# A change to a kernel

A Trainium2 kernel in raw Bass for eight cores. Each change is traced through the code before it is run; then its result is given, and at the end why.

## The inputs

From the reference program:

~~~python
D_MODEL = 2048
BATCH = 8
SEQ = 2048
DEPTH = 1
DEC_BATCH = 128
DEC_SEQ = 8
D_CONV = D_MODEL // 2
CONV_W = 3
HEAD_DIM = 64
D_ATTN = D_MODEL // 2
N_HEADS = D_ATTN // HEAD_DIM
N_KV_HEADS = N_HEADS // 4
GROUP = N_HEADS // N_KV_HEADS
D_KV = N_KV_HEADS * HEAD_DIM
WINDOW = 128
BLOCK = WINDOW
LN_EPS = 1e-5
ALPHA = (2 * DEPTH) ** 0.25
BETA = (8 * DEPTH) ** -0.25
NEG = -1e30
SPLIT_SIZES = (D_CONV, D_CONV, D_CONV, D_CONV, D_ATTN, D_KV, D_KV, D_ATTN, D_MODEL, D_MODEL)
D_IN_TOTAL = sum(SPLIT_SIZES)
SPLIT_OFFSETS = tuple(int(o) for o in np.cumsum(SPLIT_SIZES)[:-1])
def setup_inputs(seed: int = 0) -> dict:
    key = jax.random.key(seed)
    ks = jax.random.split(key, 16)
    f32 = jnp.float32
    col_scale = jnp.asarray(np.concatenate([
        np.full(D_CONV, 1.0), np.full(D_CONV, 1.0), np.full(D_CONV, BETA), np.full(D_CONV, 1.0),
        np.full(D_ATTN, 1.0), np.full(D_KV, 1.0), np.full(D_KV, BETA), np.full(D_ATTN, 1.0),
        np.full(D_MODEL, 1.0), np.full(D_MODEL, 1.0)]).astype(np.float32))
    x_prompt = jax.random.normal(ks[0], (BATCH, SEQ, D_MODEL), f32)
    x_sample = jax.random.normal(ks[1], (DEC_BATCH, DEC_SEQ, D_MODEL), f32)
    cache_k = jax.random.normal(ks[2], (DEPTH, DEC_BATCH, WINDOW, N_KV_HEADS, HEAD_DIM), f32)
    cache_v = jax.random.normal(ks[3], (DEPTH, DEC_BATCH, WINDOW, N_KV_HEADS, HEAD_DIM), f32) * BETA
    state_conv = jax.random.normal(ks[4], (DEPTH, DEC_BATCH, CONV_W - 1, D_CONV), f32) * BETA
    w_in = jax.random.normal(ks[5], (DEPTH, D_MODEL, D_IN_TOTAL), f32) * (D_MODEL ** -0.5) * col_scale
    conv_w = jax.random.normal(ks[6], (DEPTH, CONV_W, D_CONV), f32) * (CONV_W ** -0.5)
    attn_sinks = jax.random.normal(ks[7], (DEPTH, N_HEADS), f32) * 0.5
    w_conv_out = jax.random.normal(ks[8], (DEPTH, D_CONV, D_MODEL), f32) * (D_CONV ** -0.5) * BETA
    w_attn_out = jax.random.normal(ks[9], (DEPTH, D_ATTN, D_MODEL), f32) * (D_ATTN ** -0.5) * BETA
    w_out = jax.random.normal(ks[10], (DEPTH, D_MODEL, D_MODEL), f32) * (D_MODEL ** -0.5) * BETA
    ln_g = 1.0 + 0.02 * jax.random.normal(ks[11], (DEPTH, D_MODEL), f32)
    ln_b = 0.02 * jax.random.normal(ks[12], (DEPTH, D_MODEL), f32)
    return {"x_prompt": x_prompt, "x_sample": x_sample, "cache_k": cache_k, "cache_v": cache_v,
            "state_conv": state_conv, "w_in": w_in, "conv_w": conv_w, "attn_sinks": attn_sinks,
            "w_conv_out": w_conv_out, "w_attn_out": w_attn_out, "w_out": w_out,
            "ln_g": ln_g, "ln_b": ln_b}
~~~

## The kernel

This version passes the check below. Parts that the changes do not touch are left out, as marked.

~~~python
import numpy as np
from contextlib import ExitStack
import concourse.bass as bass
import concourse.mybir as mybir
from concourse.bass_utils import run_bass_kernel_spmd
F32, BF16 = mybir.dt.float32, mybir.dt.bfloat16
AF = mybir.ActivationFunctionType
ALU = mybir.AluOpType
D = 2048; DC = 1024; NH = 16; NKV = 4; HD = 64; WIN = 128
NCORES = 8; SEQ = 2048; NSEQ = 16; DS = 8
NTOK = SEQ + NSEQ * DS
ALPHA2 = 2.0 * float(2.0 ** 0.25)
LN_EPS4 = 4e-5
NEGBIG = -1e30
CUTS = [(0, 512), (512, 512), (1024, 512), (1536, 384), (1920, 256)]
NCUT = 5
TILES_OF = [range(0, 4), range(4, 8), range(8, 12), range(12, 15), range(15, 17)]
CUT_OF = [t // 4 if t < 12 else 3 if t < 15 else 4 for t in range(17)]
SLOPES = [2.0 ** (-8.0 * (h + 1) / NH) for h in range(NH)]
NRING = 8
HALVES = [(0, 1), (2, 3, 4)]
UNITS = [(0, j, rp) for j in range(2) for rp in range(2)] + [(16, j, sp) for j in range(2) for sp in range(2)] + \
        [(t, j, rp) for t in range(1, 16) for j in range(2) for rp in range(2)]
def head(j, half, r):
    return 4 * (2 * j + half) + r
GROUP = [("k", 0, 1), ("k", 1, 1), ("q", 0, 1), ("q", 1, 1)]
def work_order():
    w = [("setup",)]
    w += [("k", 0, 0), ("k", 1, 0), ("q", 0, 0), ("q", 1, 0), ("group",)] + GROUP
    w += [("q", b, n) for b in range(2, 8) for n in range(2)]
    w += [("v", t) for n in range(2) for t in TILES_OF[n]]
    for n in range(2, NCUT):
        w += [("k", j, n) for j in range(2)]
        w += [("v", t) for t in TILES_OF[n]]
        w += [("q", b, n) for b in range(8)]
    w += [("qs", j) for j in range(2)]
    nu, g = len(UNITS), 0
    def unit(k):
        return UNITS[k] if 0 <= k < nu else None
    for c in range(8):
        for n in range(NCUT):
            for part in range(4):
                w += [("c", c, n, part)]
                if part == 0:
                    w += [("cg", c, n)]
                if part == 1:
                    w += [("cu", c, n)]
                if part == 3:
                    w += [("ce", c, n)]
                k = g // 2
                if g % 2 == 0:
                    w += [("n", unit(k - 1)), ("pt", unit(k - 1))] if unit(k - 1) else []
                    w += [("s", unit(k))] if unit(k) else []
                    w += [("pv", unit(k - 3))] if unit(k - 3) else []
                g += 1
    assert (g // 2) - 3 >= nu
    w += [("z", b, n) for b in range(8) for n in range(NCUT)]
    w += [("d", e, n) for half in HALVES for e in range(16) for n in half]
    w += [("e", t, nb) for t in range(8) for nb in range(2)]
    prev = None
    for t in range(17):
        for nb in range(2 if t < 8 else 0, 4):
            w += [("e", t, nb)]
            if nb == (2 if t < 8 else 0) and prev is not None:
                w += [("lb", prev)]
        w += [("la", t)]
        prev = t
    w += [("last", q) for q in range(4)]
    return w
def ordinals(work):
    n, out = {}, {}
    for it in work:
        n[it[0]] = n.get(it[0], 0) + 1
        out[it] = n[it[0]]
    return out
def build_nc():
    nc = bass.Bass("TRN2", target_bir_lowering=False, dynamic_dma_scratch_size=8192)
    def din(name, shape):
        return nc.dram_tensor(name, list(shape), F32, kind="ExternalInput").ap()
    def dout(name, shape):
        return nc.dram_tensor(name, list(shape), F32, kind="ExternalOutput").ap()
    x_d = din("x", [NTOK, D])
# ... lines 83 to 97 left out
    ss_d = din("nslope", [128, 4])
    y_d = dout("y", [NTOK, D])
    ko_d = dout("ko", [128, 512])
    vo_d = dout("vo", [2, 128, 256])
    cst_d = dout("cst", [128, 8 * 34])
    ks_d = dout("ks", [NSEQ, WIN - DS, 256])
    vs_d = dout("vs", [NSEQ, WIN - DS, 256])
    WORK = work_order()
    ORD = ordinals(WORK)
    with ExitStack() as es:
        def sb(name, shape, dt):
            return es.enter_context(nc.sbuf_tensor(name, list(shape), dt))
        def sem(name):
            return es.enter_context(nc.semaphore(name))
        XT = sb("XT", [128, 16 * NTOK], BF16)
        YC = sb("YC", [128, 8 * NTOK], BF16)
        QA = sb("QA", [128, 8 * NTOK], BF16)
        KV = sb("KV", [128, 2 * NTOK + 17 * 256], BF16)
        RING = sb("RING", [128, NRING, 2048], BF16)
        negd = sb("negd", [128, 256], BF16)
        TABS = sb("TABS", [128, 1024], BF16)
        nsnk = sb("nsnk", [128, 16], F32)
        nsnks = sb("nsnks", [128, 8], F32)
        nslope = sb("nslope_sb", [128, 4], F32)
        qscale = sb("qscale_sb", [128, 8], F32)
        cwt = sb("cwt", [128, 8, 3], F32)
        csall = sb("csall", [128, 8, 34], F32)
        us = sb("us", [128, NSEQ, 10], F32)
        nm = sb("nm", [128, 2, 4], F32)
        den = sb("den", [128, 2, 4], F32)
        rden = sb("rden", [128, 2, 4], F32)
        SCR = sb("SCR", [128, 6180], F32)
        ps = es.enter_context(nc.psum_tensor("ps", [128, 8, 512], F32))
        qT = QA[:, :].rearrange("p (k t) -> p k t", k=8)
        ycT = YC[:, :].rearrange("p (k t) -> p k t", k=8)
        wq = YC[:, 0:8 * 2048].rearrange("p (b k j) -> p b k j", b=8, k=16)
        kout = YC[:, 16384:17408].bitcast(F32).rearrange("p (j t) -> p j t", j=2)
        kcT = YC[:, 4352:8448].rearrange("p (j s t) -> p j s t", j=2, s=NSEQ)
        vc = YC[:, 8704:12800].rearrange("p (s e) -> p s e", s=NSEQ)
        qs = YC[:, 13056:14080].rearrange("p (j s r t) -> p j s r t", j=2, s=NSEQ, r=4)
        qsf = YC[:, 13056:14080].rearrange("p (j c) -> p j c", j=2)
        kT = KV[:, 0:2 * NTOK].rearrange("p (j t) -> p j t", j=2)
        vT = KV[:, 2 * NTOK:].rearrange("p (t e) -> p t e", t=17)
        tbuf = [SCR[:, 0:1040].rearrange("p (i s) -> p i s", i=4), SCR[:, 1040:2080].rearrange("p (i s) -> p i s", i=4)]
        Pn = [b_.rearrange("p (i s) -> p i s", i=4) for b_ in (SCR[:, 2080:2592].bitcast(BF16), YC[:, 15232:16256])]
        PTs = [b_.rearrange("p (c s) -> p c s", c=8) for b_ in (SCR[:, 2592:3104].bitcast(BF16), SCR[:, 3104:3616].bitcast(BF16), YC[:, 16256:17280])]
        ubuf2 = [SCR[:, 3616 + 514 * i:4130 + 514 * i] for i in range(2)]
        ubuf = [b_[:, 2:514] for b_ in ubuf2]
        gcs = SCR[:, 4644:5156]
        szb = [SCR[:, 5156:5668], gcs]
        t1b = SCR[:, 5668:6180]
        vout = gcs.rearrange("p (i e) -> p i e", i=2)
        tabs = TABS[:, :].rearrange("p (a s) -> p a s", a=4)
        dga = [SCR[:, 512 * i:512 * (i + 1)] for i in range(4)]
        mg = {0: KV[:, 0:8192], 1: SCR[:, 2048:6144].bitcast(BF16), 2: XT[:, 0:8192], 3: XT[:, 8192:14336]}
        mg = {n: mg[n].rearrange("p (k t) -> p k t", k=16) for n in mg}
        YCf = YC[:, :].bitcast(F32).rearrange("p (k t) -> p k t", k=8)
        QAf = QA[:, :].bitcast(F32).rearrange("p (k t) -> p k t", k=8)
        wo0 = qT[:, :, 0:1024]
        wo1 = RING[:, 4:8, :].rearrange("p s (k j) -> p s k j", k=4)
        wo23 = XT[:, 16384:32768].rearrange("p (b k j) -> p b k j", b=2, k=16)
        pre01 = [YCf[:, :, 512:1024], QAf[:, :, 512:1024]]
        pre23 = [XT[:, 14336:16384].bitcast(F32), XT[:, 32768:34816].bitcast(F32)]
        gvec = YCf[:, :, 256:512]
        bvec = SCR[:, 0:2048]
        yt = [RING[:, 2 * i:2 * i + 2, :].rearrange("p s e -> p (s e)").bitcast(F32) for i in range(2)]
        TABSf = TABS[:, :].bitcast(F32)
        stat = TABSf[:, 0:408].rearrange("p (t c s) -> p t c s", t=17, c=4)
        mv = TABSf[:, 408:442].rearrange("p (t s) -> p t s", t=17)
        nmean = TABSf[:, 442:459]
        rs = TABSf[:, 459:476]
        nmr = TABSf[:, 476:493]
        def merged(n, kc):
            if n == 4:
                return ycT[:, kc // 2, (kc % 2) * 256:(kc % 2) * 256 + 256]
            return mg[n][:, kc, :]
        def pre(t, nb):
            return pre01[nb][:, t % 8, :] if nb < 2 else pre23[t % 2][:, (nb - 2) * 512:(nb - 1) * 512]
        def xcut(n):
            o, w = CUTS[n]
            return XT[:, 16 * o:16 * (o + w)].rearrange("p (k t) -> p k t", k=16)
        def bank(b):
            return ps[:, b, :]
        def bankb(b):
            return ps[:, b, :].bitcast(BF16)
        def slot(i):
            return RING[:, i % NRING, :].rearrange("p (k j) -> p k j", k=16)
        d_qs = sem("d_qs"); d_const = sem("d_const"); d_tab = sem("d_tab")
        d_xq = [[sem("d_xq%d_%d" % (n, q)) for q in range(4)] for n in range(2)]
        d_x = {n: sem("d_x%d" % n) for n in range(2, NCUT)}
        d_q = [sem("d_q%d" % i) for i in range(8)]
        d_w = [sem("d_w%d" % i) for i in range(NRING)]
        d_cache = sem("d_cache"); d_keep = sem("d_keep"); d_ko = sem("d_ko"); d_vo = sem("d_vo"); d_cst = sem("d_cst")
        d_wo = [sem("d_wo0"), None, sem("d_wo2"), sem("d_wo3")]
        d_gb = sem("d_gb")
        d_x01 = [sem("d_x01_%d" % i) for i in range(8)]
        d_x23 = [sem("d_x23_0"), sem("d_x23_1")]
        d_y = [sem("d_y0"), sem("d_y1")]
        p_k = sem("p_k"); p_v = sem("p_v"); p_q = sem("p_q"); p_c = sem("p_c"); p_z = sem("p_z"); p_d = sem("p_d")
        p_e = sem("p_e")
        p_s = sem("p_s"); d_pt = [sem("d_pt%d" % i) for i in range(3)]; p_pv = sem("p_pv")
        a_k = sem("a_k"); a_v = sem("a_v"); a_q = sem("a_q"); v_q = sem("v_q"); v_ko = sem("v_ko"); v_vo = sem("v_vo")
        v_neg = sem("v_neg"); v_qs = sem("v_qs")
        v_sk = sem("v_sk"); v_t = sem("v_t"); a_e = sem("a_e"); v_rd = sem("v_rd"); v_n = sem("v_n"); a_pv = sem("a_pv")
        a_cg = sem("a_cg"); v_cc = sem("v_cc"); v_cu = sem("v_cu"); a_cz = sem("a_cz"); v_t1 = sem("v_t1"); v_s1 = sem("v_s1"); v_s2 = sem("v_s2")
        v_t2 = sem("v_t2"); v_t3 = sem("v_t3"); v_ce = sem("v_ce"); a_cs = sem("a_cs")
        a_z = sem("a_z"); v_z1 = sem("v_z1"); v_z = sem("v_z")
        a_dc = sem("a_dc"); a_da = sem("a_da"); v_dc = sem("v_dc"); v_da = sem("v_da"); v_d = sem("v_d")
        v_e = sem("v_e"); v_b = sem("v_b")
        v_ag = sem("v_ag"); v_nm = sem("v_nm"); a_ln = sem("a_ln"); a_rs = sem("a_rs"); a_nr = sem("a_nr"); a_la = sem("a_la")
        v_lg = sem("v_lg"); g_lb = sem("g_lb"); v_l1 = sem("v_l1"); v_l2 = sem("v_l2")
        RINGLOADS = [(0, p_k, ORD[("k", 0, NCUT - 1)]), (1, p_k, ORD[("k", 1, NCUT - 1)]), (2, p_v, 17), (3, p_v, 17)]
        RINGLOADS += [(12 + 4 * c + part, p_c, ORD[("c", c, NCUT - 1, part)]) for c in range(8) for part in range(4)]
        RINGLOADS += [(44 + b, p_z, ORD[("z", b, NCUT - 1)]) for b in range(8)]
        for half in HALVES:
            for e_ in range(16):
                last = 4 * (ORD[("d", e_, half[-1])] - 1)
                RINGLOADS += [(52 + 3 * e_, p_d, last + 1), (53 + 3 * e_, p_d, last + 2), (54 + 3 * e_, p_d, last + 4)]
        RINGLOADS += [(100 + i, None, 0) for i in range(4)]
        R_CONV, R_Z, R_D, R_WO = 4, 36, (44, 92), 140
        QUARTERED = range(12, 40)
        def ring_ready(e, i):
            e.wait_ge(d_w[i % NRING], 16 * sum(4 if k in QUARTERED else 1 for k in range(i % NRING, i + 1, NRING)))
        QV, q_cnt = {}, [0, 0]
        for it in WORK:
            if it[0] == "q":
                k_ = (it[1] + it[2]) % 2
                q_cnt[k_] += 1
                QV[it] = (k_, q_cnt[k_])
        UN = {u: i for i, u in enumerate(UNITS)}
        XB, r_ = {}, 0
        for it in WORK:
            if it[0] in ("k", "v", "q", "z", "e"):
                XB[it] = r_ % 8
                r_ += 1
            elif it[0] == "d":
                XB[it] = r_ % 8
                r_ += 4
        BS, BPV = (4, 5), 7
        def unit_lo(u):
            return 128 if u[0] == 0 else 0
        def prog_pe(e):
            free = {b: [] for b in range(8)}
            def take(b, *until):
                for s, val in free[b]:
                    e.wait_ge(s, val)
                free[b] = list(until)
                return b
            for it in WORK:
                kind, o_ = it[0], ORD[it]
# ... lines 248 to 265 left out
                elif kind in ("k", "q", "z"):
# ... lines 267 to 274 left out
                    elif kind == "q":
                        e.wait_ge(d_q[b_], 16)
                        wv = wq[:, b_]
                        k_, val = QV[it]
# ... lines 279 to 335 left out
                elif kind == "pv":
# ... lines 337 to 339 left out
                    P = PTs[UN[u] % 3].rearrange("p (a r b) s -> p a b r s", a=2, r=2)
                    e.wait_ge(d_pt[UN[u] % 3], 16 * (UN[u] // 3 + 1))
                    e.wait_ge(a_v, ORD[("v", t)])
                    if t < 16:
# ... lines 344 to 348 left out
                    else:
# ... lines 350 to 354 left out
                        for si in range(2):
                            for sl in range(4):
                                for half in range(2):
# ... lines 358 to 360 left out
                                    ins = e.matmul(bank(b)[hs, c0:c0 + 32], lhsT=vc[:, 4 * (2 * h_ + si) + sl, g * 64:(g + 1) * 64], rhs=P[:, half, 0, si, 32 * sl:32 * sl + 32],
                                                   start=False, stop=si == 1 and sl == 3, tile_position=(0, half * 64))
                    ins.then_inc(p_pv, 1)
                elif kind == "c":
                    c, n, part = it[1:]
# ... lines 366 to 375 left out
                elif kind == "d":
                    ee, n = it[1:]
                    o, w = CUTS[n]
                    for part in range(4):
# ... lines 380 to 385 left out
                        else:
# ... lines 387 to 391 left out
                            for kc in range(8):
                                ins = e.matmul(bank(b)[:, 0:w], lhsT=slot(i)[:, 8 * (part - 2) + kc, :], rhs=src[:, kc, o:o + w], start=kc == 0, stop=kc == 7)
                        ins.then_inc(p_d, 1)
                elif kind == "e":
                    t, nb = it[1:]
# ... lines 397 to 402 left out
                    else:
                        e.wait_ge(d_wo[nb], 16)
                    e.wait_ge(v_d, ORD[("d", 15, n)])
                    for kc in range(16):
# ... lines 407 to 412 left out
                        ins = e.matmul(bank(b), lhsT=merged(n, kc)[:, off:off + 128], rhs=rhs, start=kc == 0, stop=kc == 15)
                    ins.then_inc(p_e, 1)
        def prog_act(e):
            e.wait_ge(d_qs, 16)
            for it in WORK:
                kind, o_ = it[0], ORD[it]
                if kind == "k":
                    j, n = it[1:]
                    o, w = CUTS[n]
                    e.wait_ge(p_k, o_)
                    e.activation(out=kT[:, j, o:o + w], in_=bank(XB[it])[:, 0:w], func=AF.Copy, bias=0.0, scale=1.0).then_inc(a_k, 1)
                elif kind == "v":
                    t = it[1]
                    e.wait_ge(p_v, o_)
                    e.activation(out=vT[:, t, :], in_=bank(XB[it])[:, 0:256], func=AF.Copy, bias=0.0, scale=1.0).then_inc(a_v, 1)
                elif kind == "q":
                    b_, n = it[1:]
                    if QV[it][0] == 1:
                        o, w = CUTS[n]
                        e.wait_ge(p_q, o_)
                        e.activation(out=qT[:, b_, o:o + w], in_=bank(XB[it])[:, 0:w], func=AF.Identity, bias=0.0,
                                     scale=qscale[:, b_:b_ + 1]).then_inc(a_q, 1)
                elif kind == "s":
                    u = it[1]
# ... lines 437 to 443 left out
                elif kind == "pv":
                    u = it[1]
                    t, j, h_ = u
                    e.wait_ge(p_pv, o_)
                    if t < 16:
                        e.activation(out=qT[:, 4 * j + 2 * h_:4 * j + 2 * h_ + 2, t * 128:(t + 1) * 128],
# ... lines 450 to 475 left out
                elif kind == "z":
# ... lines 477 to 481 left out
                    else:
                        e.wait_ge(v_ce, 8 * NCUT)
                    e.activation(out=szb[o_ % 2][:, 0:w], in_=bank(XB[it])[:, 0:w], func=AF.Tanh, bias=0.0, scale=0.5).then_inc(a_z, 1)
                elif kind == "d":
                    w = CUTS[it[2]][1]
                    k = 2 * (o_ % 2)
                    if o_ > 2:
                        e.wait_ge(v_d, o_ - 2)
                    e.wait_ge(p_d, 4 * (o_ - 1) + 1)
                    e.activation(out=dga[k][:, 0:w], in_=bank(XB[it])[:, 0:w], func=AF.Tanh, bias=0.0, scale=0.5).then_inc(a_dc, 1)
                    e.wait_ge(p_d, 4 * (o_ - 1) + 2)
                    e.activation(out=dga[k + 1][:, 0:w], in_=bank((XB[it] + 1) % 8)[:, 0:w], func=AF.Tanh, bias=0.0, scale=0.5).then_inc(a_da, 1)
                elif kind == "la":
                    t = it[1]
# ... lines 496 to 507 left out
                    for nb in range(2):
                        e.activation(out=yt[t % 2][:, nb * 512:(nb + 1) * 512], in_=pre(t, nb), func=AF.Identity, scale=rs[:, t:t + 1],
                                     bias=nmr[:, t:t + 1]).then_inc(a_la, 1)
                    e.activation(out=yt[t % 2][:, 1024:2048], in_=pre23[t % 2], func=AF.Identity, scale=rs[:, t:t + 1], bias=nmr[:, t:t + 1]).then_inc(a_la, 1)
        def prog_dve(e):
            e.wait_ge(d_qs, 16)
            for it in WORK:
                kind, o_ = it[0], ORD[it]
                if kind == "k":
                    j, n = it[1:]
                    if n == 4:
                        e.wait_ge(a_k, o_)
                        e.tensor_copy(out=kout[:, j, :], in_=bank(XB[it])[:, 0:256]).then_inc(v_ko, 1)
                elif kind == "v":
                    t = it[1]
                    if t >= 15:
                        e.wait_ge(a_v, o_)
                        e.tensor_copy(out=vout[:, t - 15, :], in_=bank(XB[it])[:, 0:256]).then_inc(v_vo, 1)
                elif kind == "q":
                    b_, n = it[1:]
                    if QV[it][0] == 0:
                        o, w = CUTS[n]
                        e.wait_ge(p_q, o_)
                        e.tensor_scalar(out=qT[:, b_, o:o + w], in0=bank(XB[it])[:, 0:w], scalar1=qscale[:, b_:b_ + 1], scalar2=None,
                                        op0=ALU.mult).then_inc(v_q, 1)
                elif kind == "qs":
                    j = it[1]
                    e.wait_ge(p_q, 8 * NCUT)
                    e.wait_ge(a_q, q_cnt[1])
                    e.wait_ge(v_q, q_cnt[0])
                    e.tensor_copy(out=qs[:, j], in_=qT[:, 4 * j:4 * j + 4, SEQ:NTOK].rearrange("p r (s t) -> p s r t", s=NSEQ)).then_inc(v_qs, 1)
                elif kind == "s":
                    u = it[1]
                    t, j, h_ = u
                    k, lo = UN[u] % 2, unit_lo(u)
                    if o_ == 1:
                        e.wait_ge(d_const, 16 * 5)
                        e.tensor_scalar(out=nsnk[:], in0=nsnk[:], scalar1=-1.0, scalar2=None, op0=ALU.mult).then_inc(v_neg, 1)
                        e.tensor_scalar(out=nsnks[:], in0=nsnks[:], scalar1=-1.0, scalar2=None, op0=ALU.mult).then_inc(v_neg, 1)
                        e.memset(Pn[0], 0.0).then_inc(v_neg, 1)
                        e.wait_ge(p_q, 8 * NCUT)
                        e.wait_ge(d_ko, 16)
                        e.memset(Pn[1], 0.0).then_inc(v_neg, 1)
                        e.wait_ge(v_neg, 4)
                        e.wait_ge(d_tab, 32)
                    if o_ > 2:
                        e.wait_ge(v_n, 4 * (o_ - 2))
                    sk = nsnk[:, (2 * j + h_) * 4:(2 * j + h_) * 4 + 4] if t < 16 else nsnks[:, 4 * j:4 * j + 4]
                    e.tensor_copy(out=tbuf[k][:, :, 256:257], in_=sk.rearrange("p (i o) -> p i o", o=1)).then_inc(v_sk, 1)
                    e.wait_ge(p_s, o_)
                    e.wait_ge(v_sk, o_)
                    for i in range(4):
                        half, ri = i // 2, i % 2
                        S = bank(BS[half])[:, ri * 256 + lo:ri * 256 + 256]
                        if t < 16:
                            e.tensor_tensor_reduce(out=tbuf[k][:, i, lo:256], in0=S, in1=negd[:, lo:256], scale=-SLOPES[head(j, half, 2 * h_ + ri)],
                                                   scalar=sk[:, i:i + 1], op0=ALU.add, op1=ALU.min, accum_out=nm[:, k, i:i + 1]).then_inc(v_t, 1)
                        else:
                            sq = 2 * h_ + ri
                            e.tensor_tensor_reduce(out=tbuf[k][:, i, 0:256], in0=S, in1=tabs[:, sq, :], scale=nslope[:, 2 * j + half:2 * j + half + 1],
                                                   scalar=sk[:, i:i + 1], op0=ALU.add, op1=ALU.min, accum_out=nm[:, k, i:i + 1]).then_inc(v_t, 1)
                elif kind == "n":
                    u = it[1]
                    k, lo = UN[u] % 2, unit_lo(u)
                    e.wait_ge(a_e, 4 * o_)
                    e.reciprocal(out=rden[:, k, :], in_=den[:, k, :]).then_inc(v_rd, 1)
                    e.wait_ge(v_rd, o_)
                    if o_ > 2:
                        e.wait_ge(d_pt[(UN[u] - 2) % 3], 16 * ((UN[u] - 2) // 3 + 1))
                    for i in range(4):
                        e.tensor_scalar(out=Pn[UN[u] % 2][:, i, lo:256], in0=tbuf[k][:, i, lo:256], scalar1=rden[:, k, i:i + 1], scalar2=None,
                                        op0=ALU.mult).then_inc(v_n, 1)
                elif kind == "cu":
                    c, n = it[1:]
                    w = CUTS[n][1]
                    u, up = ubuf[o_ % 2], ubuf[(o_ - 1) % 2]
                    wp = w if n < 4 else 128
                    if n == 0:
                        if c > 0:
                            e.wait_ge(a_cs, c)
# ... lines 588 to 592 left out
                    if n == 4:
# ... lines 594 to 596 left out
                        e.tensor_tensor(out=us[:, :, 2:10], in0=gcs[:, 128:256].rearrange("p (b t) -> p b t", b=NSEQ),
                                        in1=bank(1)[:, 128:256].rearrange("p (b t) -> p b t", b=NSEQ), op=ALU.mult)
                    e.tensor_tensor(out=u[:, 0:wp], in0=gcs[:, 0:wp], in1=bank(1)[:, 0:wp], op=ALU.mult).then_inc(v_cu, 1)
                elif kind == "ce":
                    c, n = it[1:]
# ... lines 602 to 608 left out
                    e.wait_ge(v_cc, ORD[("cu", c, n)])
                    for i, (tt, u0, u1, u2_) in enumerate(parts):
                        ins = e.tensor_scalar(out=tt, in0=u0, scalar1=cwt[:, c, 0:1], scalar2=None, op0=ALU.mult)
                    ins.then_inc(v_t1, 1)
                    e.wait_ge(a_cz, o_)
                    e.scalar_tensor_tensor(out=szb[0][:, 0:w], in0=szb[0][:, 0:w], scalar=1.0, in1=bank(3)[:, 0:w], op0=ALU.add, op1=ALU.mult).then_inc(v_s1, 1)
                    e.wait_ge(v_t1, o_)
                    for i, (tt, u0, u1, u2_) in enumerate(parts):
                        ins = e.scalar_tensor_tensor(out=tt, in0=u1, scalar=cwt[:, c, 1:2], in1=tt, op0=ALU.mult, op1=ALU.add)
                    ins.then_inc(v_t2, 1)
                    e.wait_ge(v_s1, o_)
                    e.tensor_tensor(out=szb[0][:, 0:w], in0=szb[0][:, 0:w], in1=bank(2)[:, 0:w], op=ALU.mult).then_inc(v_s2, 1)
                    e.wait_ge(v_t2, o_)
                    for i, (tt, u0, u1, u2_) in enumerate(parts):
                        ins = e.scalar_tensor_tensor(out=tt, in0=u2_, scalar=cwt[:, c, 2:3], in1=tt, op0=ALU.mult, op1=ALU.add)
                    ins.then_inc(v_t3, 1)
                    e.wait_ge(v_t3, o_)
                    e.wait_ge(v_s2, o_)
                    if c == 7 and n == 0:
                        e.wait_ge(p_pv, len(UNITS))
                    e.scalar_tensor_tensor(out=ycT[:, c, o:o + w], in0=t1b[:, 0:w], scalar=0.5, in1=szb[0][:, 0:w], op0=ALU.mult, op1=ALU.mult).then_inc(v_ce, 1)
                elif kind == "z":
                    b_, n = it[1:]
                    o, w = CUTS[n]
                    sz = szb[o_ % 2][:, 0:w]
                    e.wait_ge(a_z, o_)
                    e.scalar_tensor_tensor(out=sz, in0=sz, scalar=1.0, in1=bank(XB[it])[:, 0:w], op0=ALU.add, op1=ALU.mult).then_inc(v_z1, 1)
                    e.wait_ge(v_z1, o_)
                    e.wait_ge(a_pv, len(UNITS))
                    e.scalar_tensor_tensor(out=qT[:, b_, o:o + w], in0=sz, scalar=0.5, in1=qT[:, b_, o:o + w], op0=ALU.mult, op1=ALU.mult).then_inc(v_z, 1)
                elif kind == "d":
                    ee, n = it[1:]
                    o, w = CUTS[n]
                    k = 2 * (o_ % 2)
                    e.wait_ge(a_dc, o_)
                    e.wait_ge(p_d, 4 * (o_ - 1) + 3)
                    e.scalar_tensor_tensor(out=dga[k][:, 0:w], in0=dga[k][:, 0:w], scalar=1.0, in1=bank((XB[it] + 2) % 8)[:, 0:w], op0=ALU.add,
                                           op1=ALU.mult).then_inc(v_dc, 1)
                    e.wait_ge(a_da, o_)
                    e.wait_ge(p_d, 4 * o_)
                    e.scalar_tensor_tensor(out=dga[k + 1][:, 0:w], in0=dga[k + 1][:, 0:w], scalar=1.0, in1=bank((XB[it] + 3) % 8)[:, 0:w], op0=ALU.add,
                                           op1=ALU.mult).then_inc(v_da, 1)
                    e.wait_ge(v_dc, o_)
                    e.wait_ge(v_da, o_)
                    e.tensor_tensor(out=merged(n, ee), in0=dga[k][:, 0:w], in1=dga[k + 1][:, 0:w], op=ALU.add).then_inc(v_d, 1)
                elif kind == "e":
                    t, nb = it[1:]
                    if nb < 2:
                        e.wait_ge(d_x01[t % 8], 32 * (t // 8 + 1))
                    else:
                        e.wait_ge(d_x23[t % 2], 16 * (t // 2 + 1))
                    e.wait_ge(p_e, o_)
                    e.scalar_tensor_tensor(out=pre(t, nb), in0=pre(t, nb), scalar=ALPHA2, in1=bank(XB[it]), op0=ALU.mult, op1=ALU.add).then_inc(v_e, 1)
                    e.wait_ge(v_e, o_)
                    e.bn_stats(out=stat[:, t, nb, :], in_=pre(t, nb)).then_inc(v_b, 1)
                elif kind == "la":
                    t = it[1]
                    e.wait_ge(v_b, ORD[("e", t, 3)])
                    e.bn_aggr(out=mv[:, t, :], in_=stat[:, t]).then_inc(v_ag, 1)
                    e.wait_ge(v_ag, o_)
                    e.tensor_scalar(out=nmean[:, t:t + 1], in0=mv[:, t, 0:1], scalar1=-1.0, scalar2=None, op0=ALU.mult).then_inc(v_nm, 1)
                elif kind == "lb":
                    t = it[1]
                    e.wait_ge(a_la, 3 * o_)
                    e.wait_ge(d_gb, 32)
                    y8 = yt[t % 2].rearrange("p (k e) -> p k e", k=8)
                    e.tensor_tensor(out=y8, in0=y8, in1=gvec, op=ALU.mult).then_inc(v_lg, 1)
                elif kind == "last":
                    def first(q):
                        yq = yt[0][:, q * 512:(q + 1) * 512].rearrange("p (k e) -> p k e", k=2)
                        e.scalar_tensor_tensor(out=yq, in0=pre(16, q).rearrange("p (k e) -> p k e", k=2), scalar=nmean[:, 16:17],
                                               in1=gvec[:, 2 * q:2 * q + 2, :], op0=ALU.add, op1=ALU.mult).then_inc(v_l1, 1)
                    q = it[1]
                    if q == 0:
# ... lines 683 to 690 left out
                    e.scalar_tensor_tensor(out=yq, in0=yq, scalar=rs[:, 16:17], in1=bvec[:, q * 512:(q + 1) * 512], op0=ALU.mult,
                                           op1=ALU.add).then_inc(v_l2, 1)
        def prog_pool(e):
            def ring_load(i):
                src, _, _ = RINGLOADS[i]
                if i >= NRING:
                    _, s, val = RINGLOADS[i - NRING]
                    e.wait_ge(s, val)
                src_ap = w_d[src] if i < R_WO else wo_d[1][:, (i - R_WO) * 2048:(i - R_WO + 1) * 2048]
                e.dma_start(out=RING[:, i % NRING, :], in_=src_ap).then_inc(d_w[i % NRING], 16)
            def x_quarter(n, q):
                lo = 16 * CUTS[n][0] + 2048 * q
                e.dma_start(out=XT[:, lo:lo + 2048], in_=xt_d[:, lo:lo + 2048]).then_inc(d_xq[n][q], 16)
            def q_load(b_):
                e.dma_start(out=YC[:, b_ * 2048:(b_ + 1) * 2048], in_=w_d[4 + b_]).then_inc(d_q[b_], 16)
            x_quarter(0, 0)
            ring_load(0)
# ... lines 708 to 723 left out
            for i in range(4, 8):
                ring_load(i)
            e.wait_ge(p_q, 8 * NCUT)
            e.wait_ge(d_ko, 16)
            e.dma_start(out=YC[:, 4352:8448], in_=ckt_d[:, :]).then_inc(d_cache, 16)
            e.dma_start(out=vc, in_=cv_d.rearrange("b s e -> s b e")).then_inc(d_cache, 16)
            for i in range(8, 12):
# ... lines 731 to 735 left out
                    e.wait_ge(s, val)
                e.wait_ge(p_c, 20 * (q // 16 + 1) + (q % 16) * 20 // 16)
                e.dma_start(out=RING[:, i % NRING, quarter * 512:(quarter + 1) * 512],
                            in_=w_d[RINGLOADS[i][0]][:, quarter * 512:(quarter + 1) * 512]).then_inc(d_w[i % NRING], 16)
            for i in range(40, R_WO + 4):
                ring_load(i)
                if i == R_D[1] + 12:
                    e.wait_ge(p_d, 4 * 16 * len(HALVES[0]))
                    e.dma_start(out=wo0, in_=wo_d[0].rearrange("p (k j) -> p k j", k=8)).then_inc(d_wo[0], 16)
            e.wait_ge(p_d, 4 * 16 * NCUT)
            for nb in range(2, 4):
                e.dma_start(out=XT[:, nb * 8192:(nb + 1) * 8192], in_=wo_d[nb]).then_inc(d_wo[nb], 16)
            e.wait_ge(d_gb, 32)
            for t in range(16):
                e.wait_ge(v_lg, t + 1)
                e.tensor_tensor(out=yt[t % 2], in0=yt[t % 2], in1=bvec, op=ALU.add).then_inc(g_lb, 1)
        def prog_sp(e):
            e.dma_start(out=qscale[:], in_=qs_d[:, :]).then_inc(d_qs, 16)
            e.wait_ge(p_v, 1)
# ... lines 755 to 757 left out
            e.wait_ge(v_ko, 2)
            e.dma_start(out=ko_d[:, :], in_=YC[:, 16384:17408].bitcast(F32)).then_inc(d_ko, 16)
            e.wait_ge(v_vo, 2)
            for i in range(2):
                e.dma_start(out=vo_d[i], in_=vout[:, i, :]).then_inc(d_vo, 16)
            def transpose(u):
                k = UN[u]
                e.wait_ge(v_n, 4 * (k + 1))
                if k >= 3:
                    e.wait_ge(p_pv, k - 2)
                e.dma_start_transpose(out=PTs[k % 3], in_=Pn[k % 2].rearrange("p i s -> p (i s)")).then_inc(d_pt[k % 3], 16)
            for u in UNITS[:9]:
                transpose(u)
            e.dma_start(out=ks_d[:, :, :], in_=ck_d[:, DS:WIN, :]).then_inc(d_keep, 16)
            e.dma_start(out=vs_d[:, :, :], in_=cv_d[:, DS:WIN, :]).then_inc(d_keep, 16)
            for u in UNITS[9:]:
                transpose(u)
            e.wait_ge(a_cs, 8)
            e.dma_start(out=cst_d.rearrange("p (c r) -> p c r", c=8), in_=csall[:]).then_inc(d_cst, 16)
            def x01_load(t):
                for nb in range(2):
                    e.dma_start(out=pre(t, nb), in_=x_d[t * 128:(t + 1) * 128, nb * 512:(nb + 1) * 512]).then_inc(d_x01[t % 8], 16)
            def x23_load(t):
                e.dma_start(out=pre23[t % 2], in_=x_d[t * 128:(t + 1) * 128, 1024:2048]).then_inc(d_x23[t % 2], 16)
            e.wait_ge(p_d, 4 * 16 * NCUT)
            for t in range(8):
                x01_load(t)
            x23_load(0)
            x23_load(1)
            e.wait_ge(v_d, 16 * NCUT)
            e.dma_start(out=gvec, in_=g_d.rearrange("p (k e) -> p k e", k=8)).then_inc(d_gb, 16)
            e.dma_start(out=bvec, in_=b_d[:, :]).then_inc(d_gb, 16)
            for t in range(16):
                e.wait_ge(a_la, 3 * (t + 1))
                if t + 2 < 17:
                    x23_load(t + 2)
                if t + 8 < 17:
                    x01_load(t + 8)
# ... lines 796 to 840 left out
_NC_CACHE = {}
def kernel(x_prompt, x_sample, cache_k, cache_v, state_conv, w_in, conv_w, attn_sinks,
# ... lines 843 to 850 left out
    def blk(w):
        nk = w.shape[0] // 128
        return w.reshape(nk, 128, 128).transpose(1, 0, 2).reshape(128, nk * 128)
    def cols(c0):
        return blk(w_in[:, c0:c0 + 128])
# ... lines 856 to 893 left out
    R = res.results
    y_prompt = np.stack([R[c]["y"][0:SEQ] for c in range(NCORES)]).astype(f32)
    y_sample = np.concatenate([R[c]["y"][SEQ:].reshape(NSEQ, DS, D) for c in range(NCORES)], axis=0).astype(f32)
    def natural(c):
        return R[c]["ko"].reshape(128, 2, 256).transpose(2, 1, 0).reshape(256, NKV, HD)
    def state(c):
        return R[c]["cst"].reshape(128, 8, 34).transpose(2, 1, 0).reshape(34, DC)
# ... lines 901 to 910 left out
~~~

## The check

Each version is built for the chip and then run in the instruction-level simulator with its race detector on. The run must end, and the outputs must be finite and agree with the reference within bounds. A version can fail by a data race, a semaphore race, a deadlock, NaN or inf, wrong values, a read of memory that it has not written, or a refusal by the build. The simulator fills memory that was never written with NaN and refuses most reads of bytes that still belong to an earlier tile. The race detector takes semaphore waits and drains, with what follows from them, as order. Queue order serves between TensorE's matmuls and transposes, except in the row-tile case below; on another engine it does not order a compute instruction's write after an earlier compute instruction's read, whatever the distance. It also counts as data races, when nothing orders them, two engines on one PSUM bank and 32-partition quadrant, reads included; two matmuls from different row tiles of one tiling mode into one bank and quadrant; and two Pool instructions in which different Q7 cores both read or both write the same 16 partitions, the cores being counted from each operand's start partition. A wait on an engine's compute instruction covers its earlier compute instructions. Most reads of SBUF or PSUM bytes last written under another tensor's name are refused, padding included.

## Change 1, to the kernel above

~~~diff
--- before.py
+++ after.py
@@ -47,13 +47,12 @@
                     w += [("cu", c, n)]
                 if part == 3:
                     w += [("ce", c, n)]
-                k = g // 2
-                if g % 2 == 0:
-                    w += [("n", unit(k - 1)), ("pt", unit(k - 1))] if unit(k - 1) else []
-                    w += [("s", unit(k))] if unit(k) else []
-                    w += [("pv", unit(k - 3))] if unit(k - 3) else []
-                g += 1
-    assert (g // 2) - 3 >= nu
+                if part == 0 or part == 2 and n < 4:
+                    w += [("n", unit(g - 1)), ("pt", unit(g - 1))] if unit(g - 1) else []
+                    w += [("pv", unit(g - 3))] if unit(g - 3) else []
+                    w += [("s", unit(g))] if unit(g) else []
+                    g += 1
+    assert g - 3 >= nu
     w += [("z", b, n) for b in range(8) for n in range(NCUT)]
     w += [("d", e, n) for half in HALVES for e in range(16) for n in half]
     w += [("e", t, nb) for t in range(8) for nb in range(2)]
@@ -173,6 +172,8 @@
             return mg[n][:, kc, :]
         def pre(t, nb):
             return pre01[nb][:, t % 8, :] if nb < 2 else pre23[t % 2][:, (nb - 2) * 512:(nb - 1) * 512]
+        def xin(t, nb):
+            return pre(0, nb + 2) if t == 0 and nb < 2 else pre(t, nb)
         def xcut(n):
             o, w = CUTS[n]
             return XT[:, 16 * o:16 * (o + w)].rearrange("p (k t) -> p k t", k=16)
@@ -189,7 +190,7 @@
         d_w = [sem("d_w%d" % i) for i in range(NRING)]
         d_cache = sem("d_cache"); d_keep = sem("d_keep"); d_ko = sem("d_ko"); d_vo = sem("d_vo"); d_cst = sem("d_cst")
         d_wo = [sem("d_wo0"), None, sem("d_wo2"), sem("d_wo3")]
-        d_gb = sem("d_gb")
+        d_gb = sem("d_gb"); d_xe = sem("d_xe")
         d_x01 = [sem("d_x01_%d" % i) for i in range(8)]
         d_x23 = [sem("d_x23_0"), sem("d_x23_1")]
         d_y = [sem("d_y0"), sem("d_y1")]
@@ -653,12 +654,14 @@
                     e.tensor_tensor(out=merged(n, ee), in0=dga[k][:, 0:w], in1=dga[k + 1][:, 0:w], op=ALU.add).then_inc(v_d, 1)
                 elif kind == "e":
                     t, nb = it[1:]
-                    if nb < 2:
-                        e.wait_ge(d_x01[t % 8], 32 * (t // 8 + 1))
+                    if t == 0 and nb < 2:
+                        e.wait_ge(d_xe, 16)
+                    elif nb < 2:
+                        e.wait_ge(d_x01[t % 8], 32 * (t // 8 + (t % 8 > 0)))
                     else:
                         e.wait_ge(d_x23[t % 2], 16 * (t // 2 + 1))
                     e.wait_ge(p_e, o_)
-                    e.scalar_tensor_tensor(out=pre(t, nb), in0=pre(t, nb), scalar=ALPHA2, in1=bank(XB[it]), op0=ALU.mult, op1=ALU.add).then_inc(v_e, 1)
+                    e.scalar_tensor_tensor(out=pre(t, nb), in0=xin(t, nb), scalar=ALPHA2, in1=bank(XB[it]), op0=ALU.mult, op1=ALU.add).then_inc(v_e, 1)
                     e.wait_ge(v_e, o_)
                     e.bn_stats(out=stat[:, t, nb, :], in_=pre(t, nb)).then_inc(v_b, 1)
                 elif kind == "la":
@@ -742,7 +745,7 @@
                 if i == R_D[1] + 12:
                     e.wait_ge(p_d, 4 * 16 * len(HALVES[0]))
                     e.dma_start(out=wo0, in_=wo_d[0].rearrange("p (k j) -> p k j", k=8)).then_inc(d_wo[0], 16)
-            e.wait_ge(p_d, 4 * 16 * NCUT)
+            e.wait_ge(p_e, 3)
             for nb in range(2, 4):
                 e.dma_start(out=XT[:, nb * 8192:(nb + 1) * 8192], in_=wo_d[nb]).then_inc(d_wo[nb], 16)
             e.wait_ge(d_gb, 32)
@@ -766,12 +769,10 @@
                 if k >= 3:
                     e.wait_ge(p_pv, k - 2)
                 e.dma_start_transpose(out=PTs[k % 3], in_=Pn[k % 2].rearrange("p i s -> p (i s)")).then_inc(d_pt[k % 3], 16)
-            for u in UNITS[:9]:
+            for u in UNITS:
                 transpose(u)
             e.dma_start(out=ks_d[:, :, :], in_=ck_d[:, DS:WIN, :]).then_inc(d_keep, 16)
             e.dma_start(out=vs_d[:, :, :], in_=cv_d[:, DS:WIN, :]).then_inc(d_keep, 16)
-            for u in UNITS[9:]:
-                transpose(u)
             e.wait_ge(a_cs, 8)
             e.dma_start(out=cst_d.rearrange("p (c r) -> p c r", c=8), in_=csall[:]).then_inc(d_cst, 16)
             def x01_load(t):
@@ -779,11 +780,14 @@
                     e.dma_start(out=pre(t, nb), in_=x_d[t * 128:(t + 1) * 128, nb * 512:(nb + 1) * 512]).then_inc(d_x01[t % 8], 16)
             def x23_load(t):
                 e.dma_start(out=pre23[t % 2], in_=x_d[t * 128:(t + 1) * 128, 1024:2048]).then_inc(d_x23[t % 2], 16)
+            e.wait_ge(p_d, 4 * 16 * len(HALVES[0]))
+            e.dma_start(out=pre23[0], in_=x_d[0:128, 0:1024]).then_inc(d_xe, 16)
             e.wait_ge(p_d, 4 * 16 * NCUT)
-            for t in range(8):
+            for t in range(1, 8):
                 x01_load(t)
+            x23_load(1)
+            e.wait_ge(v_e, 2)
             x23_load(0)
-            x23_load(1)
             e.wait_ge(v_d, 16 * NCUT)
             e.dma_start(out=gvec, in_=g_d.rearrange("p (k e) -> p k e", k=8)).then_inc(d_gb, 16)
             e.dma_start(out=bvec, in_=b_d[:, :]).then_inc(d_gb, 16)
~~~

### Trace

**Step 1. Hunks in order.**
- `work_order`: units are placed at `part == 0 or part == 2 and n < 4`. `pv` moves ahead of `s`. `g` now counts units, with `assert g - 3 >= nu`.
- New `xin(t, nb)`: for t = 0, nb < 2 it names `pre(0, nb + 2)`, which is `pre23[0]`.
- New semaphore `d_xe`.
- DVE `e`: tile 0, nb < 2 waits on `d_xe`; `d_x01` counts change; `in0` becomes `xin`.
- Pool: the gate before the `wo2`/`wo3` loads goes from `p_d` 320 to `p_e` 3.
- SP: all transposes now come before the `ks`/`vs` copies.
- SP: x columns 0 to 1023 of tile 0 load early into `pre23[0]`; `x01_load(0)` is gone; `x23_load(0)` follows `v_e` 2.

**Step 2. Slot count of the new schedule.** `UNITS` has 4 + 4 + 15·4 = 68 entries. Each c gives two slots for each of n = 0..3 and one for n = 4, so 9 per c and 72 in all. The assert reads 72 - 3 = 69 >= 68 and holds. At slot g the items are `n(g-1)`, `pt(g-1)`, `pv(g-3)`, `s(g)`. First trips: g = 0 gives only `s(0)`; g = 3 gives `n(2)`, `pv(0)`, `s(3)`. Middle: g = 36 opens c = 4. Last: `n(67)` falls at g = 68 and `pv(67)` at g = 70.

**Step 3. Does moving `pv` ahead of `s` create a cycle inside a slot?** At slot g, PE's `pv(g-3)` waits on `d_pt`, so on the transpose of unit g-3. That transpose waits `v_n` 4·(g-2), given by `n(g-3)` in slot g-2, and `p_pv` g-5, given earlier on PE. DVE's `n(g-1)` waits `a_e` 4·g (units up to g-1) and the transpose of unit g-3. DVE's `s(g)` waits `v_n` 4·(g-1), units up to g-2. All of these point to earlier slots, so the swap alone closes nothing. The bank lists of `take` are partly left out and are not guessed at.

**Step 4. Which waits depend on where the units lie relative to the conv items?** `Pn[1]` is `YC[:, 15232:16256]` and `PTs[2]` is `YC[:, 16256:17280]`. Row c = 7 of `ycT` starts at 7·2176 = 15232, so writing it destroys both. The guard in DVE's `ce` is unchanged:

`if c == 7 and n == 0:` / `e.wait_ge(p_pv, len(UNITS))`

It asks for 68 increments of `p_pv`, one per `pv` unit, through `ins.then_inc(p_pv, 1)`. Is every unit's DVE work ahead of this point in DVE's program?

In the old order a unit slot came every two parts. Each c has 20 parts, so c = 7 opened at part count 140 with k = 70, and `pv(67)` was listed after ("c", 7, 0, 0). `n(67)` came at k = 68, inside c = 6. The guard at part 3 of (7, 0) then came after everything it needs.

In the new order c = 7 opens at g = 7·9 = 63. Its slots are g = 63 and 64 (n = 0), 65 and 66 (n = 1), 67 and 68 (n = 2), 69 and 70 (n = 3), 71 (n = 4). `ce(7, 0)` is listed at part 3 of n = 0, after slot 64 and before slot 65.

**Step 5. Following DVE to that line.** When DVE reaches the guard it has issued `n` for units up to 63 and `s` for units up to 64. Still behind it in its own program are `n(64)` at g = 65, `n(65)`, `n(66)`, and `n(67)` at g = 68, plus `s(65)` to `s(67)`.

How high can `p_pv` climb meanwhile? SP's transpose of unit 64 has `e.wait_ge(v_n, 4 * (k + 1))`, which is 260. DVE has given 4·64 = 256. So `d_pt[64 % 3]` never receives unit 64's increment. PE's `pv(64)` waits `e.wait_ge(d_pt[UN[u] % 3], 16 * (UN[u] // 3 + 1))`, which is 16·22 = 352. The semaphore d_pt[1] has served units 1, 4, ..., 61, which is 21 transposes, or 336. PE stops there at the latest, with `p_pv` at most 64 (units 0 to 63). The guard needs 68.

Could another engine supply the missing `v_n`? It is incremented only in DVE's `n` branch, which lies after the blocked wait. The cycle is: DVE `ce(7,0)` → `p_pv` 68 → PE `pv(64)` → `d_pt` → SP transpose(64) → `v_n` 260 → DVE `n(64)`, queued behind `ce(7,0)`. No schedule avoids it, since each engine follows its program.

**Step 6. Remaining hunks, briefly.** `d_x01`: tile 8 waits 32·(1 + 0) = 32 on `d_x01[0]`, whose first load is now `x01_load(8)`; tile 16 waits 64; tile 1 waits 32; tile 9 waits 64. These counts agree.

The early load writes `XT[:, 14336:16384]`, the tail of cut 1, after `p_d` 128. That is every `d` item of `HALVES[0]`, the last readers of cuts 0 and 1. `mg[3]` ends at 14336, so there is no overlap with it.

`e(0, 0)` and `e(0, 1)` read `pre23[0]` and raise `v_e` to 2, and SP waits for that value before `x23_load(0)` overwrites the buffer. The new in-place target `pre(0, 0)` is written by DVE after `p_e`, and `in0` was filled under `d_xe`.

Pool's `p_e` 3 comes after all `d` matmuls in PE order, and MATMULs complete in program order by the Trainium skill's TensorE page. The XT range 16384:32768 is therefore no longer being read. The first `e` items have nb < 2 and need `wo0` and `wo1`, loaded before this gate, so it adds no cycle.

Moving `ks`/`vs` behind the transposes only delays them. `vector` operands stay one PSUM tensor and one SBUF tensor.

**Step 7. Weighing.** The tail hunks trace clean. The reordering leaves `ce(7, 0)` waiting for `pv` work whose `n` items now sit behind it on the same engine. That is certain on every schedule and comes before the changed tail code runs. The forecast is that the run should stall in c = 7, with DVE waiting for `p_pv` 68, and never end.

Verdict before the run: it deadlocks (chance of passing: 3 in 100).

### Result

The version deadlocked.

~~~text
DeadlockException: Deadlock detected!
simulate(): machine quiescent with 5 timeline(s) still parked — deadlock:
  Core 0: PE waits for DVE, DVE waits for PE.
  Core 0: PE is stuck at I-5022 (EventSemaphore, just after kernel.py:348): v_t (Sem173) is 260 and must be >= 264. DVE I-18299 (ISA, kernel.py:564) would add 1, but comes 15 instructions after I-15615, where DVE is stuck; 11 more instructions would add to it.
  Core 0: DVE is stuck at I-15615 (EventSemaphore, just before kernel.py:630): p_pv (Sem163) is 64 and must be >= 68. PE I-5072 (Matmult, kernel.py:348) would add 1, but comes 50 instructions after I-5022, where PE is stuck; 3 more instructions would add to it.
  Core 0: PL is stuck at I-17420 (EventSemaphore, just before kernel.py:741): p_c (Sem155) is 147 and must be >= 148. PE I-5047 (Matmult, kernel.py:375) would add 1, but comes 25 instructions after I-5022, where PE is stuck; 12 more instructions would add to it.
  Core 0: SP is stuck at I-17889 (EventSemaphore, just before kernel.py:771): v_n (Sem176) is 256 and must be >= 260. DVE I-15621 (TensorScalarPtr, kernel.py:579) would add 1, but comes 6 instructions after I-15615, where DVE is stuck; 15 more instructions would add to it.
  Core 0: ACT is stuck at I-13048 (EventSemaphore, just before kernel.py:443): v_t (Sem173) is 260 and must be >= 261. DVE I-18299 (ISA, kernel.py:564) would add 1, but comes 15 instructions after I-15615, where DVE is stuck; 11 more instructions would add to it.
~~~

## Trying a fix

Step 5 found this fault: DVE at I-15615 is `ce(7, 0)` with `p_pv` 64 below 68, and SP at `v_n` 256 below 260 is the transpose of unit 64. The set-off is `part == 2 and n < 4`. One repair is to list slot 70, which holds `pv(67)`, before that `ce`.

~~~diff
--- before.py
+++ after.py
@@ -48,5 +48,5 @@
                 if part == 3:
                     w += [("ce", c, n)]
-                if part == 0 or part == 2 and n < 4:
+                if part == 0 or part == 2 and (n < 4 or c < 6):
                     w += [("n", unit(g - 1)), ("pt", unit(g - 1))] if unit(g - 1) else []
                     w += [("pv", unit(g - 3))] if unit(g - 3) else []
~~~

Six channel blocks with ten slots and one with nine put 69 slots before c = 7. Slot 68 with `n(67)` falls in c = 6, and slot 70 with `pv(67)` at part 2 of (7, 0), ahead of the guard. The total is 78, so the assert reads 75 >= 68. The remaining risk is the changed tail, which the stall kept from running; its counts and buffer ranges agree in the printed lines, so a pass is likely. Chance of passing: 88 in 100.

The patched version passed the check.

The run confirms that 69 slots before `c` = 7 end the stall, and that the changed tail passes with them; the patched version was not run on a chip. The patch cures the fault: the guard stays, and everything it counts is now listed before it. It gives up the single slot at n = 4 for `c` = 0 to 5, a part of the change. Another place is an extra slot in a wider cut, untried.

## Why change 1 failed

The deciding rule, from code and message, is that an engine runs its own program in order, so a wait for a total can end only if all that the waiting engine itself must do for it is listed before the wait. In the kernel before the change the guard was already there, and the spacing protected it: `c` = 7 opened at k = 70, with unit 67's `pv` listed before `ce` of (7, 0). A chip would hang too (not run); the Trainium skill's page on debugging hangs lists unsatisfiable semaphore waits as a cause.

The trace in hindsight. The forecast was right. Step 5 decided it, on step 4's slot count. Two wordings slip: in step 1 `g` counts slots, 72 of them for 68 units, and in step 6 `pre(0, 0)` is no longer an in-place target, since its `in0` is now `pre23[0]`. Step 5's loop runs through `pv(64)` and `d_pt`, but PE stopped earlier, waiting for `v_t` 264, likely at `s(66)` in left-out lines; "PE stops there at the latest" allows that. Step 3 left the `take` bank lists open, and the message does not show them. Step 6's tail checks recount correctly; the first run stopped before reaching that code, and the patched version ran it unchanged and passed.

To carry over. When work items move in a shared program order, find each wait on a total of all items and check that, on the waiting engine, everything needed for that total is still listed before it.
